# A change to a kernel

A Trainium2 kernel in raw Bass. Each change is traced through the code before it is run; then its result is given, and at the end why.

## The inputs

From the reference program:

~~~python
D_MODEL = 1024
BATCH = 1
SEQ = 512
DEPTH = 1
GRID_W = 64
CTX_LEN = 256
NA_HEADS = 8
NA_HEAD_DIM = 64
NA_WIDTH = NA_HEADS * NA_HEAD_DIM
NA_KH = 8
NA_KW = 16
NA_QB_W = 16
NA_KB_W = NA_QB_W + NA_KW
NA_NCB = GRID_W // NA_QB_W
HG_HEADS = 4
HG_DK = 128
HG_WIDTH = HG_HEADS * HG_DK
HG_CHUNK = 64
MIX_WIDTH = NA_WIDTH + HG_WIDTH
IN_COLS = 3 * NA_WIDTH + 5 * HG_WIDTH
PEER_HEADS = 8
PEER_NKEYS = 128
PEER_EXPERTS = PEER_NKEYS * PEER_NKEYS
PEER_TOPK = 16
PEER_DQ = 256
PEER_BLOCK = 128
N_MOD = 6
EPS = 1e-6
DEPTH_2 = 2
N_MEM = 256
HEAD_DIM = 64
N_MEM_HEADS = 4
MEM_WIDTH = N_MEM_HEADS * HEAD_DIM
CONV_WIDTH = D_MODEL - MEM_WIDTH
CONV_K = 3
N_Q_HEADS = CONV_WIDTH // HEAD_DIM
N_KV_HEADS = 4
GROUP = N_Q_HEADS // N_KV_HEADS
Q_WIDTH = N_Q_HEADS * HEAD_DIM
KV_WIDTH = N_KV_HEADS * HEAD_DIM
A_PROJ = 3 * CONV_WIDTH + MEM_WIDTH
B_PROJ = Q_WIDTH + MEM_WIDTH
WINDOW = 128
BLOCK = 128
REL_BUCKETS = 32
REL_MAX_DIST = 128
N_A = DEPTH_2 // 2
N_B = DEPTH_2 - N_A
def setup_inputs(seed=0):
    out = dict(first_inputs(seed))
    for name, value in second_inputs(seed + 1).items():
        if name != "x":
            out[name + "_2"] = value
    return out
def setup_inputs(seed=0):
    import zlib
    import numpy as np
    out = dict(_drawn_inputs(seed))
    spreads = {}
    factors = {'b_mod': 3.397,
     'norm1': 3.205,
     'na_rpb': 8.0,
     'hg_lb': 3.259,
     'hg_norm': 4.134,
     'kv_norm_2': 6.553,
     'b_sinks_2': 8.0,
     'mem_norm_2': 8.0}
    for name, (base, spread) in spreads.items():
        noise = np.random.default_rng([zlib.crc32(name.encode()), seed]).standard_normal(out[name].shape)
        drawn = base * np.exp(spread * noise) if base else spread * noise
        out[name] = jnp.asarray(drawn.astype(out[name].dtype))
    for name, factor in factors.items():
        out[name] = (out[name] * factor).astype(out[name].dtype)
    return out
~~~

## The kernel

This version passes the check below. Parts that the changes do not touch are left out, as marked.

~~~python
from contextlib import ExitStack
import collections
import math
import numpy as np
import concourse.bass as bass
from concourse import mybir
from concourse.alu_op_type import AluOpType as ALU
ACT = mybir.ActivationFunctionType
AX = mybir.AxisListType
F32 = mybir.dt.float32
F32R = mybir.dt.float32r
U32 = mybir.dt.uint32
ds = bass.ds
P = 128
D, T, L, MEM = 1024, 512, 256, 256
KC = D // P
# ... lines 17 to 27 left out
PE_H, NKEYS, TOPK = 8, 128, 16
KV_H, GROUP, SWA_H = 4, 3, 12
# ... lines 30 to 42 left out
def bucket_starts():
# ... lines 44 to 47 left out
    bucket = np.where(dist < half, dist, np.minimum(far, BUCKETS - 1))
    return [int(np.argmax(bucket >= b)) if (bucket >= b).any() else MAXD for b in range(BUCKETS)] + [MAXD]
class Chain:
    def __init__(self, engine, sem):
        self.engine, self.sem, self.done, self.turn = engine, sem, 0, 0
    def __call__(self, ins):
        self.done = self.done + 1
        ins.then_inc(self.sem, 1)
        self.engine.wait_ge(self.sem, self.turn + self.done)
    def loop(self, i, per):
        self.before, self.per, self.turn, self.done = self.done, per, i * per + self.done, 0
    def end(self, turns):
        assert self.done == self.per, (self.done, self.per)
        self.done, self.turn = self.before + turns * self.per, 0
def program(nc, io, out):
    whole = ExitStack()
    where = {}
    def sb(name, shape, dt=F32, on=whole):
        tensor = on.enter_context(nc.sbuf_tensor(name, shape, dt))
        where[name] = nc.sbuf_base - 4 * math.prod(shape[1:])
        return tensor
    def sem(name):
        return whole.enter_context(nc.semaphore(name))
# ... lines 71 to 89 left out
    w_landed = [sem(f"w_landed{u}") for u in range(SLOTS)]
    mm_done = [sem(f"mm_done{u}") for u in range(SLOTS)]
# ... lines 92 to 94 left out
        sp.nop(nofuse=True)
# ... lines 96 to 106 left out
    hi_ready = [sem(f"hi_ready{u}") for u in range(SPLIT)]
    split_done = [sem(f"split_done{u}") for u in range(SPLIT)]
    rhs_hi_ready, rhs_ready = sem("rhs_hi_ready"), sem("rhs_ready")
# ... lines 110 to 113 left out
        sp.nop(nofuse=True)
# ... lines 115 to 123 left out
    def weights(w, c0, n=P):
        return w[ds(c0, P), :].rearrange("p (k n) -> p k n", n=n)
# ... lines 126 to 128 left out
    with front:
        MODW = 2 * P
        M_FIRST, M_ALL = 8, 6 * D // MODW
        w_hi = sb("fr_w_hi", [P, 3, KC, P], F32R, on=front)
        w_lo = sb("fr_w_lo", [P, 3, KC, P], F32R, on=front)
        x_hi = sb("fr_x_hi", [P, KC, T], F32R, on=front)
# ... lines 135 to 147 left out
        def load_qkv(sp, r):
            for u in range(3):
                load_split(sp, u, r, (wslot[:, u, :, :], weights(io["w_in"], r * P + u * NA_H * DH)))
# ... lines 151 to 153 left out
        first_q, first_z, first_vT = early[:, 0:T], early[:, T:T + T + L], early[:, T + T + L:T + 2 * (T + L)]
        with ExitStack() as local:
# ... lines 156 to 167 left out
            c_rows = sb("na_c_rows", [P, D], on=local)
            rstd_c = sb("na_rstd_c", [P, L], on=local)
            qT = wring[:, 3 * D:4 * D].rearrange("p (a t) -> p a t", a=2)
            kT = wring[:, 4 * D:4 * D + 2 * (T + L)].rearrange("p (a t) -> p a t", a=2)
# ... lines 172 to 176 left out
            def mod_tile(m):
                return (first_ring if m < M_FIRST else later_ring)[m % 4].rearrange("p (k n) -> p k n", n=MODW if m < M_FIRST else D)
            c_in, c_ready, mod_dotted = stage_sem("na_c_in"), stage_sem("na_c_ready"), stage_sem("na_mod_dotted")
            consts_in, x_in, mod_in = sem("consts_in"), [sem(f"x_in{n}") for n in range(3)], [sem(f"mod_in{u}") for u in range(4)]
            padded, silu_ready, x_squared, x_added, x_rooted = [stage_sem(f"na_{x}") for x in ("padded", "silu_ready", "x_squared", "x_added", "x_rooted")]
            mod_used, mod_evac, mod_summed, gained = sem("mod_used"), sem("mod_evac"), sem("mod_summed"), sem("mod_gained")
# ... lines 183 to 227 left out
            with nc.Block() as block:
                @block.sync
                def _(sp):
                    def load_mod(m):
# ... lines 232 to 237 left out
                        src = weights(io["w_mod"], m * P, MODW) if m < M_FIRST else io["w_mod_rows"][(m - M_FIRST) * MODW:(m - M_FIRST + 1) * MODW, :].rearrange("(j p) n -> p j n", p=P)
                        sp.dma_start(mod_tile(m), src).then_inc(mod_in[m % 4], 16)
                    def load_bias(r):
                        if r >= 2:
                            sp.wait_ge(logits, 2 * BLOCKS * (r - 1))
                        sp.dma_start(bias[:, r % 2, 0:ZERO, :], io["na_bias"][r * P:(r + 1) * P, :].rearrange("p (s n) -> p s n", s=ZERO)).then_inc(bias_in[r % 2], 16)
                    sp.dma_start(const[:, :], io["const_small"]).then_inc(consts_in, 16)
                    for half in range(2):
                        sp.dma_start(xT[:, 4 * half:4 * half + 4, :], io["x"][:, half * 4 * T:(half + 1) * 4 * T].rearrange("p (k t) -> p k t", t=T)).then_inc(x_in[half], 16)
                    sp.dma_start(ctxT, io["ctx"].rearrange("p (k t) -> p k t", t=L)).then_inc(x_in[2], 16)
                    sp.dma_start(c_rows[:, :], io["c_row"].broadcast_to([P, D])).then_inc(c_in, 16)
# ... lines 249 to 267 left out
                    for u, column in enumerate(HG_FIRST):
                        load_split(sp, u, PAIRS, (wslot[:, u, :, :], weights(io["w_in"], HG_COL0 + column * HG_WIDTH)))
                    for m in range(19, M_ALL):
                        load_mod(m)
                    for u, column in enumerate((2, 4)):
                        load_split(sp, u, PAIRS + 1, (wslot[:, u, :, :], weights(io["w_in"], HG_COL0 + column * HG_WIDTH)))
# ... lines 274 to 391 left out
                def _(act):
# ... lines 393 to 399 left out
                    def stage(r, j):
# ... lines 401 to 408 left out
                        elif j >= PIECES:
                            dst = {HQ: first_q, HF: first_z[:, 0:T], HFC: first_z[:, T:], HV: first_vT[:, 0:T], HVC: first_vT[:, T:]}[j]
# ... lines 411 to 454 left out
                    act.activation(rstd[:, :], ps[:, 4, :], ACT.Ln, scale=1.0 / D, bias=eps[:, 0:1]).then_inc(x_rooted, 1)
                    act.wait_ge(x_added, KC + 4)
                    act.activation(rstd_c[:, :], ps[:, 5, 0:L], ACT.Ln, scale=1.0 / D, bias=eps[:, 0:1]).then_inc(x_rooted, 1)
# ... lines 458 to 542 left out
                    link(last)
                    full(0)
                    for k in range(2 * KC):
                        if k + 1 < 2 * KC:
                            full(k + 1)
                        low(k)
                    split_lo(dve, parts, 0, 1)
                    split_lo(dve, parts, 1, 1)
                    for n in range(UNITS + 1):
                        if n < UNITS:
                            logit(n)
                        if n:
                            prob(n - 1)
                        split_at(n, lambda u, r: split_lo(dve, parts, u, r))
                        if n > UNITS - 2:
                            split_lo(dve, parts, n - (UNITS - 1), PAIRS + 1)
                        if n == 0:
                            dve.wait_ge(c_ready, 1)
                        if n < M_ALL - M_FIRST:
                            mod_dots(M_FIRST + n)
                    dve.wait_ge(mod_dotted, 2 * (M_ALL - M_FIRST))
                    late, bias_at = mod[:, 2 * M_FIRST:, 0], ROWS_A["b_mod"] + 2 * M_FIRST
                    link(dve.tensor_tensor(late, late, vA[:, bias_at:ROWS_A["b_mod"] + 6 * KC], ALU.add))
                    dve.scalar_tensor_tensor(gain2[:, :], mod[:, 4 * KC:5 * KC, 0], 1.0, vA[:, ROWS_A["norm2"]:ROWS_A["norm2"] + KC], ALU.add, ALU.mult)
            end_ring(3, PAIRS)
            rhs_chunks[0] += 2 * KC
            for u in range(3):
                his[u] += PAIRS
                splits[u] += PAIRS
        def over(holder, name, at, shape):
# ... lines 573 to 578 stand in the diff
        head_rest = sem("wo_head_rest")
        rest_done, rest_added, rest_squared, rest_total, rest_rooted = sem("wo_rest_done"), sem("wo_rest_added"), sem("wo_rest_squared"), sem("wo_rest_total"), sem("wo_rest_rooted")
        def first_sum(n, last=False):
            return ps[:, n // 2, n % 2 * P:(n % 2 + 1) * P] if last else ps[:, n // 4, n % 4 * P:(n % 4 + 1) * P]
        HEAD_BANK, HEAD_SUM = 6, 5
        def out_first(pe, n, chunks):
            for k in chunks:
                mm = pe.matmul(first_sum(n, k == KC - 1), out_w[n][:, k, :], yT[:, k, 0:P], start=k in (0, KC - 1), stop=k >= KC - 2)
            if k >= KC - 2:
                mm.then_inc(out_first_done, 1)
        def add_first(dve, n, last, to):
            dve.scalar_tensor_tensor(to, first_sum(n, last), mod[:, 2 * KC + n, 0:1], x_first[:, n, :], ALU.mult, ALU.add).then_inc(out_first_added, 1)
        def out_rest(pe, n, chunks):
            for k in chunks:
                mm = pe.matmul(ps[:, 4 + n % 4, 0:T - P], out_w[n][:, k, :], yT[:, k, P:], start=k == 0, stop=k == KC - 1)
            if k == KC - 1:
                mm.then_inc(rest_done, 1)
        with ExitStack() as local:
            DIAG = 32
            LAYERS = LEVELS - 1
            FINE = 2
            flat = lambda x: x.rearrange("p a n -> p (a n)")
            cut = flat(xT[:, :, :])[:, 0:LEVELS * T].rearrange("p (l t) -> p l t", t=T)
            next_q = flat(xT[:, :, :])[:, LEVELS * T:]
            z = flat(hT[:, :, :])[:, 0:2 * (T + L)].rearrange("p (d t) -> p d t", d=2)
            f = flat(hT[:, :, :])[:, 2 * (T + L):4 * (T + L)].rearrange("p (d t) -> p d t", d=2)
            kd0 = flat(hT[:, :, :])[:, 4 * (T + L):5 * (T + L)]
            block_ = flat(hT[:, :, :])[:, 5 * (T + L):5 * (T + L) + NCH * DIAG].rearrange("p (c t) -> p c t", t=DIAG)
            q_key = flat(memT[:, :, :])
            q = q_key[:, 0:T]
            key = q_key[:, T:].rearrange("p (d t) -> p d t", d=2)
            b = wring[:, 3 * D:3 * D + 2 * (T + L)].rearrange("p (d t) -> p d t", d=2)
            kdT = wring[:, 3 * D + 2 * (T + L):3 * D + 3 * (T + L)].rearrange("p (t n) -> p t n", n=P)
            vT = wring[:, 3 * D + 3 * (T + L):3 * D + 4 * (T + L)]
# ... lines 613 to 637 left out
            PIECES = 6
            COLUMN = {Q: 0, F0: 1, F1: 2, V: 3, G: 4}
            WEIGHT = {Q: 0, F0: 1, V: 2, F1: 3, G: 4}
            STEPS = 5 * HG_H
            assert tuple(COLUMN[j] for j in (Q, F0, V)) == HG_FIRST
            GROUPS = (range(0, 4), range(4, LEVELS))
            assert CH == P and NA_H * DH // P + HG_H == KC
            def place(n):
                return n % 3, n // 3
            def piece_bank(r, j):
                return 2 * (j % 2) if r == 0 else 0
            def halves(x, n, d):
                half = CH >> (n + 1)
                y = x.rearrange("p (b e j) -> p b e j", e=2, j=half)
                lo, hi = y[:, :, 0, :], y[:, :, 1, :]
                return (hi, lo, lo[:, :, half - 1:half]) if d == 0 else (lo, hi, hi[:, :, 0:1])
            def both(x, n, q_at, k_at):
                half = CH >> (n + 1)
                return bass.AP(x.tensor, x.offset + q_at, [list(x.ap[0]), [k_at - q_at, 2], [2 * half, T // (2 * half)], [1, half]])
            with nc.Block() as block:
                @block.sync
                def _(sp):
                    sp.dma_start(go[:, :, :].rearrange("p a t -> p (a t)"), io["const_go"]).then_inc(go_in, 16)
                    sp.dma_start(pairs[:, :, :].rearrange("p a t -> p (a t)"), io["const_pairs"]).then_inc(masks_in, 16)
                    for r in range(1, HG_H):
                        for j in (Q, F0, V, F1, G):
                            u, t = place(5 * r + WEIGHT[j])
                            load_split(sp, u, t, (wslot[:, u, :, :], weights(io["w_in"], r * DK + HG_COL0 + COLUMN[j] * HG_WIDTH)))
                    for part, u in enumerate((0, 1)):
                        sp.wait_ge(mm_done[u], turns[u] + (STEPS - 1 - u) // 3 + 1)
                        sp.nop(nofuse=True)
# ... lines 669 to 674 stand in the diff
                        sp.dma_start(wslot[:, side, :, :], weights(io["wq"], side * P)).then_inc(w_landed[side], 16)
                @block.tensor
                def _(pe):
                    def piece(r, j):
                        bank = piece_bank(r, j)
                        if r:
                            pe.wait_ge(staged, PIECES * r + j - (j == F0))
                        elif j == VT:
                            pe.wait_ge(staged, V + 1)
                        elif j >= 2:
                            pe.wait_ge(staged, j - 1)
                        if j == VT:
                            for t in range(TT + LT):
                                mm = pe.transpose(ps[:, bank + t // 4, t % 4 * P:(t % 4 + 1) * P], (vT if r else first_vT)[:, t * P:(t + 1) * P], ident[:, :])
                            mm.then_inc(turned_v, 1)
                            return
                        u, t = place(5 * r + WEIGHT[j])
                        pe.wait_ge(split_done[u], splits[u] + t + 1)
                        if r and j == F0:
                            three_pass(pe, ps[:, bank + 1, 0:L], u, c_hi, c_lo)
                            pe.wait_ge(staged, PIECES * r + j)
                        mm = three_pass(pe, ps[:, bank, :], u, x_hi, x_lo)
                        if j in (F1, V) or j == F0 and r == 0:
                            mm = three_pass(pe, ps[:, bank + 1, 0:L], u, c_hi, c_lo)
                        mm.then_inc(mm_done[u], 1)
                    def turn_keys(i, d):
                        pe.wait_ge(kd_ready, 2 * i + d + 1)
                        if i or d:
                            pe.wait_ge(kdT_ready, 2 * i + d)
                        if i and d == 0:
                            pe.wait_ge(head_done, i)
# ... lines 706 to 816 left out
                def _(act):
# ... lines 818 to 853 left out
                    def queries(i):
# ... lines 855 to 858 left out
                        act.activation(q, next_q if i else first_q, ACT.Silu).then_inc(gates, 1)
# ... lines 860 to 1113 left out
        with ExitStack() as local:
            sq_first = sb("wo_sq", [P, KC, P], on=local)
            with nc.Block() as block:
                @block.sync
                def _(sp):
                    sp.dma_start(xT[:, :, P:], io["x"].rearrange("p (k t) -> p k t", t=T)[:, :, P:]).then_inc(x_rest_in, 16)
                    sp.dma_start(memT[:, :, :], io["mem"].rearrange("p (k t) -> p k t", t=MEM)).then_inc(mem_in, 16)
# ... lines 1121 to 1137 left out
                def _(act):
# ... lines 1139 to 1146 left out
                    act.activation(rstd[:, 0:P], ps[:, 7, T - P:], ACT.Ln, scale=1.0 / D, bias=eps[:, 0:1]).then_inc(out_total, 1)
# ... lines 1148 to 1157 left out
    FIRST = 5
    ROUTES = list(range(FIRST, PE_H)) + list(range(FIRST))
    WQ_USES = 1 + PE_H // 2
    def load_wq(sp, pair, it, h):
        for side in range(2):
            u = 2 * pair + side
            load_weights(sp, u, it, (wslot[:, u, :, :], weights(io["wq"], (2 * h + side) * P)))
    n2_scaled, n2_out = sem("n2_scaled"), sem("n2_out")
    local = whole
    RING = 14
    HK = PE_H * TOPK
    GROUPS = 4
    PER = P // GROUPS
    ROUND = PER // 8
    ROUNDS, TOKENS = PER // ROUND, GROUPS * ROUND
    PITCH = PER - ROUND
    ring = sb("pe_ring", [P, RING, D], on=local)
    FIRST_RING, OUT_RING, OUT_FREE = 5, 10, 28
    htok = sb("pe_htok", [P, TT, D], on=local)
    assert where["pe_ring"] + 4 * OUT_RING * D == where["fr_x_lo"] and where["pe_htok"] == where["fr_c_hi"]
    spot = sb("pe_spot", [P, 2, GROUPS, (ROUND + 1) * PER - ROUND], on=local)
    idx = sb("pe_idx", [P, TT, HK], U32, on=local)
    idxf = sb("pe_idxf", [P, 2, HK], on=local)
    vidx = sb("pe_vidx", [P, 2, P], U32, on=local)
    g = sb("pe_g", [P, TT, HK], on=local)
    dots = sb("pe_dots", [P, 2, HK], on=local)
    wgt = sb("pe_wgt", [P, 2, HK], on=local)
    PAIR = 2
    soft = sb("pe_soft", [P, PAIR, TOPK], on=local)
    total = sb("pe_total", [P, PAIR], on=local)
    iota16 = sb("pe_iota16", [P, TOPK + 1], on=local)
    HT = T // 2
    work = sb("la_work", [P, 10 * HT], on=local)
    flat = lambda x: x.rearrange("p a n -> p (a n)")
    s_of = [x.rearrange("p (h s n) -> p h s n", h=PE_H, s=2) for x in
            (work[:, 0:2 * D], flat(yT[:, 0:4, :]), flat(yT[:, 4:8, :]), wring[:, 4 * D:6 * D])]
    ytok = htok[:, 0, :]
    first_keysT = ring[:, FIRST_RING, :].rearrange("p (h s k) -> p h s k", s=2, k=NKEYS)
    dot_tokens = [flat(ps[:, bank:bank + 2, :]) for bank in (0, 4, 6)]
    RAW, BANKS = 5, 3
    parts_hi = sb("la_w_hi", [P, SPLIT, KC, P], F32R, on=local)
    def within(holder, name, at, shape, dt=F32):
        return nc.alloc_sbuf_tensor_at(name, shape, dt, offset=where[holder] + 4 * at)
    qT = within("la_w_hi", "pe_qT", 0, [P, 2, T])
    keysT = within("la_w_hi", "pe_keysT", 2 * T, [P, 2, 2, NKEYS])
    STAIR = 8
    CAND = TOPK + 7 * STAIR + 8
    cand = within("la_w_hi", "pe_cand", 3 * T, [P, PAIR, CAND])
    place_t, place_e, place_d = [within("la_w_hi", f"pe_place_{x}", 3 * T + PAIR * CAND + n * PAIR * TOPK, [P, PAIR, TOPK]) for n, x in enumerate("ted")]
    match = within("la_w_hi", "pe_match", 4 * T, [P, 2, PAIR * TOPK, TOPK])
    top, itopf, placef = [within("la_w_hi", f"pe_{x}", 6 * T + n * 64, [P, 2, PAIR, TOPK]) for n, x in enumerate(("top", "itopf", "placef"))]
    itop, place = [within("la_w_hi", f"pe_{x}", 6 * T + n * 64, [P, 2, PAIR, TOPK], U32) for n, x in ((3, "itop"), (4, "place"))]
    picked = within("la_w_hi", "pe_picked", 6 * T + 5 * 64, [P, 2, PAIR * TOPK])
    best, pos = within("la_w_hi", "pe_best", 6 * T + 6 * 64, [P, PAIR, TOPK]), within("la_w_hi", "pe_pos", 6 * T + 6 * 64 + 32, [P, PAIR, TOPK], U32)
    h_hi, h_lo, b_hi, b_lo = [within(holder, f"la_{x}", at, [P, KC, HT], F32R) for holder, x, at in
                              (("hT", "h_hi", 0), ("hT", "h_lo", KC * HT), ("yT", "b_hi", 0), ("yT", "b_lo", KC * HT))]
    w_raw, w_lo = within("wring", "la_w_raw", 0, [P, RAW, KC, P]), within("wring", "la_w_lo", 0, [P, RAW, KC, P], F32R)
    q_near, q_far = wring[:, 5 * D:6 * D].rearrange("p (i n) -> p i n", n=HT), htok[:, 1, :].rearrange("p (i n) -> p i n", n=HT)
    kT = sb("la_k", [P, KV_H // 2, T], on=local)
    v = sb("la_v", [P, KV_H // 2, TT, P], on=local)
    area = lambda at, n: work[:, at * HT:(at + n) * HT].rearrange("p (i n) -> p i n", n=HT)
    spare = lambda at, n: flat(ring)[:, at * HT:(at + n) * HT].rearrange("p (i n) -> p i n", n=HT)
    s_atts = [x.rearrange("p (u b) n -> p u b n", b=2) for x in (area(0, 6), spare(12, 6))]
    pTs = [x.rearrange("p (u b) n -> p u (b n)", b=2) for x in (area(6, 4), spare(18, 4))]
    v_raws = [area(4, 2), spare(22, 2)]
    biases = [within("hT", "sw_bias", 0, [P, SWA_H, 2 * P]), spare(0, SWA_H)]
    u_cv, made_cv, taps_cv, y_cv, out_cv = area(0, 2), area(2, 1), area(3, 2), area(5, 1), area(6, 2)
    gated = sb("la_gated", [P, 2 + HT], on=local)
    g_ff, up_ff, silu_ff, hid_ff = area(0, 2), area(2, 2), area(4, 2), area(6, 2)
    o_fins = [spare(28, KC), area(0, KC)]
    sqr1, total1 = spare(24, 2), spare(26, 1)[:, 0, :]
    SQR = 2
    sqr = sb("la_sqr", [P, SQR, HT], on=local)
    rstd2 = sb("la_rstd2", [P, HT], on=local)
    carry = sb("la_carry", [P, CONV // P, 2], on=local)
# ... lines 1233 to 1240 stand in the diff
                                                              sem("pe_vidx_turned"), sem("pe_vidx_ready"))
    dot_done, gelu_done, wgt_done, wgt_turned, spot_ready, v_used = (sem("pe_dot_done"), sem("pe_gelu_done"), sem("pe_wgt_done"), sem("pe_wgt_turned"),
                                                               sem("pe_spot_ready"), sem("pe_v_used"))
    y_out, y_turned, y_added, y_squared, y_summed = sem("pe_y_out"), sem("pe_y_turned"), sem("pe_y_added"), sem("pe_y_squared"), sem("pe_y_summed")
    st_landed, st_hi, st_lo, st_used = [sem(f"st_landed{u}") for u in range(RAW)], sem("st_hi"), sem("st_lo"), sem("st_used")
    st_free = [sem(f"st_free{u}") for u in range(7)]
    x_scaled, sq_done, ss_added, rooted, h_hi_in, h_lo_in, b_hi_in, b_lo_in = (sem("la_x_scaled"), sem("la_sq_done"), sem("la_ss_added"), sem("la_rooted"),
                                                                      sem("la_h_hi_in"), sem("la_h_lo_in"), sem("la_b_hi_in"), sem("la_b_lo_in"))
    cv_made, silu_done, hid_done, v_turned, v_ready, bias_in = (sem("cv_made"), sem("ff_silu_done"), sem("ff_hid_done"), sem("sw_v_turned"),
                                                          sem("sw_v_ready"), sem("sw_bias_in"))
    at_first, at_scored, at_logits, at_exps, at_probs, at_turned, at_pT, at_weighed = [sem(f"at_{x}") for x in
                                                                            ("first", "scored", "logits", "exps", "probs", "turned", "pT", "weighed")]
    sq1_done, sq1_added, ss1_done = sem("la_sq1_done"), sem("la_sq1_added"), sem("la_ss1_done")
    o_ready, o_stored, la_v, la_a = sem("la_o_ready"), sem("la_o_stored"), sem("la_v_chain"), sem("la_a_chain")
    mem_tiles = [(layer * 4 + side * 2 + pair) * P for side in range(2) for layer in range(2) for pair in range(2)]
    UNITS = [[[0], [1], [2, 3], [4, 5], [6, 7]]] + [[[0, 1], [2, 3], [4, 5], [6, 7]]] * (TT - 1)
    COUNTED = [sum(len(u) for u in UNITS[:t]) for t in range(TT + 1)]
    UNIT_U = 2 * TOPK
    GROUPS_U, GROUP_U, GROUP_V = 7, 8, 10
    EARLY, HEAD, IN_PSUM = GROUPS_U * GROUP_U, 26, 8
    AHEAD, STEP, LAG = 14, 3, 5
    TURN_AT, SUM_AT, SQUARES_AT = (96, 84), (16, 32), 60
    def gathers():
        v_next = P - 4 * UNIT_U // 2 - 3 * 12
        for j in range(P):
            yield "u", 0, j
        for j in range(v_next):
            yield "v", 0, j
        for j in range(P):
            yield "u", 1, j
# ... lines 1271 to 1301 left out
    assert len(TURN) == 2 * TT * P
# ... lines 1303 to 1313 left out
    row_spaces = ([ring[:, k, :] for k in range(RING)] + [within("hT", f"pe_more{k}", k * D, [P, D])[:, :] for k in range(4)]
                  + [kT[:, :, :].rearrange("p a n -> p (a n)"), v[:, :, :, :].rearrange("p c t n -> p (c t n)"), htok[:, 2, :], htok[:, 3, :]])
    land = [sem(f"pe_land{k}") for k in range(len(row_spaces))]
    def slots_of_gathers():
        free, uses, plan = collections.deque((k, None) for k in [*range(FIRST_RING), *range(FIRST_RING + 1, OUT_RING), FIRST_RING]), [0] * len(row_spaces), []
# ... lines 1319 to 1322 left out
            slot, was = free.popleft()
            while slot >= RING and n >= MORE[slot - RING][1]:
                slot, was = free.popleft()
            uses[slot] += 1
            plan.append((slot, uses[slot], was))
            free.append((slot, n))
        return plan
    GATHERS = slots_of_gathers()
    def row(n):
        return row_spaces[GATHERS[n][0]]
    def landed_row(eng, n):
        slot, uses, _ = GATHERS[n]
        eng.wait_ge(land[slot], 16 * uses)
    def used_before(n):
        kinds = [kind for kind, _, _ in ORDER[:n]]
        return kinds.count("u"), kinds.count("v")
    def rows_left(eng, n):
        dotted, summed = used_before(n)
        eng.wait_ge(dot_done, dotted)
        eng.wait_ge(v_used, summed)
    def runs_of(t):
        runs = [[0]]
        for j in range(1, P):
            if TURN["v", t, j] == TURN["v", t, j - 1] + 1 and len(runs[-1]) < GROUPS:
                runs[-1].append(j)
            else:
                runs.append([j])
        return runs
    def sum_bank(t, half):
        return 0 if t == 3 and half else 2
    def first_weights(h, side):
        if h < 2 or h == 4:
            return wslot[:, 2 * min(h, 2) + side, :, :]
        return ring[:, FIRST_RING + 1 + 2 * (h - 2) + side, :].rearrange("p (k n) -> p k n", n=P)
    def first_q_of(h, side):
        return ps[:, 2 + side, 0:P]
    def first_s_of(h, side):
        return ps[:, 2 + side, P:2 * P]
    def routed(eng, t, h):
        eng.wait_ge(idx_ready, COUNTED[t] + [h in u for u in UNITS[t]].index(True) + 1)
    class Beside:
        def __init__(self, *lines):
            self.tick, self.lines = 0, [[next(steps), steps] for steps in lines]
        def until(self, at):
            while self.lines:
                line = min(self.lines, key=lambda x: x[0])
                if line[0] > at:
                    return
                line[0] = next(line[1], None)
                if line[0] is None:
                    self.lines.remove(line)
        def __call__(self, share=1):
            self.tick += share
            self.until(self.tick * LAST / (TICKS - KC))
        def rest(self):
            self.until(1e9)
    CT = CONV // P
    PAIRS = 2
    FF_GROUPS = [range(0, 7), range(7, 14), range(14, FT)]
    FF_STEPS = []
    for at, group in enumerate(FF_GROUPS):
        FF_STEPS += [("in", f) for f in group[at > 0:]]
        FF_STEPS += [("in", f) for f in FF_GROUPS[at + 1][:1]] if at + 1 < len(FF_GROUPS) else []
        FF_STEPS += [("out", group)]
    N_FF = 2 * FT + KC * len(FF_GROUPS)
    MEM_UNITS, SWA_UNITS = 2 * PAIRS, SWA_H
    AT_MIX, AT_OUT0, AT_FF0 = 0, 3 * CT + PAIRS, 3 * CT + PAIRS + KC
# ... lines 1390 to 1430 left out
    OUT_ORDER = [[list(range(KC)), [CT, CT + 1] + list(range(CT))],
                 [[0, 1, 2, 6, 3, 7, 4, 5], [CT, CT + 1] + list(range(CT))]]
    def out_chunk(p, block_, c):
        return b_chunks(p, 2 * block_) + (KC if block_ else 0) + OUT_ORDER[p][block_].index(c)
    def b_chunks(p, stage):
        per = [CT + PAIRS, FT, KC + SWA_H // 2 + PAIRS, FT]
        return p * sum(per) + sum(per[:stage])
    def q_of(i):
        return q_near[:, i, :] if i < 4 else q_far[:, i - 4, :]
    def units_of(p, block_):
        mem = [(True, pr, tt) for pr in range(PAIRS) for tt in range(2)]
        return mem if block_ == 0 else mem + [(False, i, tt) for i in range(SWA_H // 2) for tt in range(2)]
    def unit_base(p, block_):
        return p * UNITS_ALL + block_ * MEM_UNITS
    def blocks_of(p, unit):
        mem, i, tt = unit
        return (0, 1) if mem or 2 * p + tt else (1,)
    def kv_chunks(p, i):
        return (range(2 * i, min(2 * i + 2, KC)) if p else range(i, min(i + 1, KC)))
    def rooted_at(p, norm):
        return [(0, -1), (0, 0), (0, 1), (0, 2), (0, 3), (1, -1), (1, 0), (0, 4), (1, 1), (1, 2), (1, 3), (1, 4)].index((p, norm)) + 1
    def h_chunks(p, norm):
        return (p * 4 + norm) * KC
    with nc.Block() as block:
        @block.sync
        def _(sp):
            def load_keys(parity, h):
                sp.dma_start(keysT[:, parity, :, :], io["keys"][h * P:(h + 1) * P, :].rearrange("p (s k) -> p s k", s=2)).then_inc(keys_in, 16)
            load_keys(0, 0)
            load_wq(sp, 1, 0, 1)
# ... lines 1461 to 1470 stand in the diff
                if i < 2:
                    sp.wait_ge(first_scored, i + 1)
                else:
                    sp.wait_ge(scored, i - 1)
                load_keys(i % 2, h)
            for n, c0 in enumerate(mem_tiles):
                load_weights(sp, n % 4, WQ_USES + n // 4, (wslot[:, n % 4, :, :], weights(io["mem_kv"], c0)))
            def tile(n, w, c0, nk=KC):
                if n >= RAW:
                    sp.wait_ge(st_used, n - RAW + 1)
                elif n < 4:
                    sp.wait_ge(mm_done[n], turns[n] + WQ_USES + len(mem_tiles) // 4)
                else:
                    routed(sp, TT - 1, PE_H - 1)
                sp.nop(nofuse=True)
                sp.dma_start(raw(n, nk), weights(w, c0)).then_inc(st_landed[n % RAW], 16)
            def ff_tiles(n, layer):
                for kind, which in FF_STEPS:
                    if kind == "in":
                        tile(n, io["gate"], (layer * FT + which) * P)
                        tile(n + 1, io["up"], (layer * FT + which) * P)
                        n += 2
                    else:
                        down = io["down"][layer * D:(layer + 1) * D, which[0] * P:(which[-1] + 1) * P]
                        for j in range(KC):
                            tile(n, down, j * P, len(which))
                            n += 1
            def store(p, k):
                sp.wait_ge(o_ready, p * KC + k + 1)
                sp.dma_start(out[k * P:(k + 1) * P, p * HT:(p + 1) * HT], o_fins[p][:, k, :]).then_inc(o_stored, 16)
            for p in range(2):
                n = p * PRODUCTS
                for pr in range(PAIRS):
                    tile(n, io["a_in"], (3 * CT + pr) * P)
                    n += 1
                for i in range(CT):
                    for c in (i, 2 * CT + i, CT + i):
                        tile(n, io["a_in"], c * P)
                        n += 1
                for j in range(KC):
                    tile(n, io["a_out"], j * P)
# ... lines 1512 to 1517 left out
                if p:
# ... lines 1519 to 1521 left out
                    sp.dma_start(biases[1], io["swa_bias"].rearrange("p (h n) -> p h n", h=SWA_H)).then_inc(bias_in, 16)
                for kind, i in QKV[p]:
                    tile(n, io["b_q"] if kind == "q" else io["w_kv"], (i + 2 * (kind == "v")) * P)
                    n += 1
                if p == 0:
                    sp.wait_ge(st_used, AT_KV)
                    sp.nop(nofuse=True)
                    sp.dma_start(biases[0][:, :, :], io["swa_bias"].rearrange("p (h n) -> p h n", h=SWA_H)).then_inc(bias_in, 16)
                for j in range(KC):
                    tile(n, io["b_out"], j * P)
# ... lines 1532 to 1537 left out
        def _(pool):
            def slot_free(n):
# ... lines 1540 to 1542 left out
                    pool.wait_ge(dot_done if kind == "u" else v_used, t * P + j + 1)
                elif n and RING <= slot < RING + 4:
                    pool.wait_ge(s_ready, PE_H)
                    pool.wait_ge(h_left, TT - 1)
                elif OUT_RING <= slot < RING:
                    pool.wait_ge(rest_done, KC)
                elif slot == FIRST_RING:
                    pool.wait_ge(first_scored, FIRST)
                elif FIRST_RING < slot < OUT_RING:
                    pool.wait_ge(first_q, 2 * ((slot - FIRST_RING + 1) // 2))
                elif n and slot >= RING + 6:
                    pool.wait_ge(dot_done, (slot - RING - 3) * HK)
            pool.memset(spot[:, :, :, :], 0.0).then_inc(spot_clear, 1)
            for n, (kind, t, j) in enumerate(gathers()):
                slot_free(n)
                if kind == "u":
                    if j % TOPK == 0:
                        routed(pool, t, j // TOPK)
                    pool.nop(nofuse=True)
                    pool.indirect_dma_start(row(n), None, io["u"], bass.IndirectOffsetOnAxis(idx[:, t, j:j + 1], 0)).then_inc(land[GATHERS[n][0]], 16)
                else:
                    if j == 0:
                        pool.wait_ge(vidx_ready, t + 1)
                    pool.nop(nofuse=True)
                    at = token(j)
                    pool.indirect_dma_start(row(n), None, io["v"], bass.IndirectOffsetOnAxis(vidx[:, t % 2, at:at + 1], 0)).then_inc(land[GATHERS[n][0]], 16)
        @block.tensor
        def _(pe):
            def first_query(h):
                if h < 2:
# ... lines 1573 to 1579 stand in the diff
                    if h == 0:
                        pe.wait_ge(n2_out, k + 1)
                    for side in range(2):
                        mm = pe.matmul(first_q_of(h, side), first_weights(h, side)[:, k, :], hT[:, k, 0:P], start=k == 0, stop=k == KC - 1)
                        if k == KC - 1 and h < 2:
                            mm.then_inc(mm_done[2 * h + side], 1)
                        elif k == KC - 1:
                            mm.then_inc(first_q, 1)
            def first_score(h):
# ... lines 1589 to 1595 stand in the diff
                    mm = pe.matmul(first_s_of(h, side), qT[:, side, h % 2 * P:(h % 2 + 1) * P], keys, start=True, stop=True)
                mm.then_inc(first_scored, 1)
            def add_rest_square(n):
                if n == 0:
                    pe.wait_ge(first_s, FIRST)
                pe.wait_ge(rest_squared, n + 1)
                mm = pe.matmul(ps[:, 3, 0:T - P], ones[:, :], hT[:, n, P:], start=n == 0, stop=n == KC - 1)
                if n == KC - 1:
                    mm.then_inc(rest_total, 1)
            def add_mem_squares(first):
                if first == 0:
                    pe.wait_ge(first_s, FIRST)
                for g in (first, first + 1):
                    pe.wait_ge(mem_squared, g + 1)
                    for half in range(2):
                        mm = pe.matmul(ps[:, 2, 0:MEM], ones[:, :], mem_sq[g % 2][:, half * MEM:(half + 1) * MEM], start=g + half == 0, stop=g + half == 4)
                    mm.then_inc(mem_summed, 1)
            def route(i, h):
                col0 = P if h < FIRST else 0
                if i:
                    pe.wait_ge(q_ready, 2 * i)
                for side in range(2):
                    weights_in(pe, 2 * (i % 2) + side, 1 + i // 2)
                for side in range(2):
                    u = 2 * (i % 2) + side
                    for k in range(KC):
                        if i == 0:
                            pe.wait_ge(n2_out, KC + k + 1)
                        mm = pe.matmul(ps[:, 4 + side, col0:], wslot[:, u, k, :], hT[:, k, col0:], start=k == 0, stop=k == KC - 1)
                    mm.then_inc(mm_done[u], 1)
# ... lines 1626 to 1761 left out
            def attention(p, block_, n, midway=lambda s: None):
                units, base = units_of(p, block_), unit_base(p, block_)
                s_att, pT, out_bank = s_atts[p], pTs[p], out_banks[p]
                def score(u):
# ... lines 1766 to 1774 left out
                    for b in range(2):
                        rows = slice(64 * b, 64 * b + 64)
                        if mem:
                            keys = mem_kv[rows, block_, i * MEM:(i + 1) * MEM]
                        else:
                            now = 2 * p + tt
                            keys = kT[rows, i // GROUP, (now - 1 + blocks[0]) * P:(now + 1) * P]
                        if b:
                            pe.wait_ge(at_first, base + u + 1)
                        mm = pe.matmul(score_bank(p, u)[:, b * HT + blocks[0] * P:(b + 1) * HT], q[rows, tt * P:(tt + 1) * P], keys, start=True, stop=True)
# ... lines 1785 to 2014 left out
        def _(act):
            link = Chain(act, la_a)
            def route(i, h):
                col0 = P if h < FIRST else 0
                for side in range(2):
# ... lines 2020 to 2023 left out
                    else:
                        act.wait_ge(first_scored, FIRST)
# ... lines 2026 to 2031 left out
            def first_out(h):
                if h >= 2:
                    act.wait_ge(first_scored, h - 1)
                for side in range(2):
                    if h < 2:
                        projected(act, 2 * h + side, 0)
                    else:
                        act.wait_ge(first_q, 2 * (h - 2) + side + 1)
                    act.activation(qT[:, side, h % 2 * P:(h % 2 + 1) * P], first_q_of(h, side), ACT.Copy).then_inc(first_q_out, 1)
            def first_left(h):
                act.wait_ge(first_scored, h + 1)
                for side in range(2):
                    last = act.activation(s_of[0][:, h, side, :], first_s_of(h, side), ACT.Copy)
                last.then_inc(first_s, 1)
# ... lines 2046 to 2054 left out
            def rest_roots():
                act.wait_ge(mem_summed, 4)
                act.activation(rstd2[:, :], ps[:, 2, 0:MEM], ACT.Ln, scale=1.0 / D, bias=eps[:, 1:2]).then_inc(rest_rooted, 1)
                act.wait_ge(rest_total, 1)
                act.activation(rstd[:, P:], ps[:, 3, 0:T - P], ACT.Ln, scale=1.0 / D, bias=eps[:, 0:1]).then_inc(rest_rooted, 1)
# ... lines 2060 to 2078 left out
            def place_weights(t, r):
                act.wait_ge(wgt_turned, t + 1)
                if t == 0 and r == 0:
                    act.wait_ge(spot_clear, 1)
# ... lines 2083 to 2129 left out
            def root(p, norm):
# ... lines 2131 to 2138 left out
                link(act.activation(rstd[:, cols], bank, ACT.Ln, scale=1.0 / D, bias=eps[:, e:e + 1]))
# ... lines 2140 to 2321 left out
            for h in range(2, FIRST):
# ... lines 2323 to 2391 left out
        def _(dve):
            link = Chain(dve, pe_v)
            def best_keys(t, heads):
                n = len(heads)
                for h in heads:
                    if t == 0 and h < FIRST:
                        dve.wait_ge(first_s, h + 1)
# ... lines 2399 to 2438 left out
            def experts(t, u, heads):
# ... lines 2440 to 2461 left out
                dve.scalar_tensor_tensor(idx[:, t, cols], picked[:, 0, 0:n * TOPK], float(NKEYS), picked[:, 1, 0:n * TOPK], ALU.mult, ALU.add)
                if t >= 2:
                    dve.wait_ge(vidx_turned, t - 1)
                dve.scalar_tensor_tensor(idxf[:, t % 2, cols], picked[:, 0, 0:n * TOPK], float(NKEYS), picked[:, 1, 0:n * TOPK], ALU.mult, ALU.add).then_inc(idx_ready, 1)
# ... lines 2466 to 2888 left out
def na_bias_table(rpb):
# ... lines 2890 to 2893 left out
    for b in (0, 1, NA_NB - 1):
# ... lines 2895 to 2898 left out
        at.append([np.where(inside, h * NDR * NDC + entry, rpb.size) for h in range(NA_H)])
    at = np.asarray(at).reshape(3, NA_H // 2, 2, P, NA_KH * 2 * NA_KW).transpose(1, 3, 2, 0, 4)
    return padded[at].reshape(NA_H // 2 * P, -1)
def swa_bias_table(rel):
# ... lines 2903 to 2907 left out
    at = np.stack([np.where(inside, bucket * SWA_H + h, rel.size) for h in range(SWA_H)], 1)
# ... lines 2909 to 2913 left out
def layout(inputs):
# ... lines 2915 to 2919 left out
    out = {
# ... lines 2921 to 2927 left out
        "w_mod": tiled(a["w_mod"][0][:, :2 * D], 2 * P), "w_mod_rows": a["w_mod"][0][:, 2 * D:].T, "c_row": a["c"].reshape(1, D), "w_in": tiled(a["w_in"][0]), "w_out": tiled(a["w_out"][0]),
        "na_bias": na_bias_table(a["na_rpb"][0]), "swa_bias": swa_bias_table(a["rel_bias_2"]),
        "wq": tiled(a["peer_wq"][0]), "keys": a["peer_keys"][0].transpose(0, 3, 1, 2).reshape(PE_H * DK, 2 * NKEYS), "u": a["peer_u"][0], "v": a["peer_v"][0],
# ... lines 2931 to 2937 left out
def kernel(**inputs):
# ... lines 2939 to 2941 left out
    arrays, io = {}, {}
    for name, a in layout(inputs).items():
        arrays[f"in_{name}"] = a
        io[name] = nc.dram_tensor(f"in_{name}", a.shape, mybir.dt.from_np(a.dtype), kind="ExternalInput").ap()
    out = nc.dram_tensor("out", (D, T), F32, kind="ExternalOutput").ap()
    program(nc, io, out)
    r = run_bass_kernel_spmd(nc, [arrays], core_ids=[0])
    return np.ascontiguousarray(r.results[0]["out"].reshape(D, T).T).reshape(1, T, D)
~~~

## The check

Each version is built for the chip and then run in the instruction-level simulator with its race detector on. The run must end, and the outputs must be finite and agree with the reference within bounds. A version can fail by a data race, a semaphore race, a deadlock, NaN or inf, wrong values, a read of memory that it has not written, or a refusal by the build. The simulator fills memory that was never written with NaN and refuses most reads of bytes that still belong to an earlier tile. The race detector takes semaphore waits and drains, with what follows from them, as order. Queue order serves between TensorE's matmuls and transposes, except in the row-tile case below; on another engine it does not order a compute instruction's write after an earlier compute instruction's read, whatever the distance. It also counts as data races, when nothing orders them, two engines on one PSUM bank and 32-partition quadrant, reads included; two matmuls from different row tiles of one tiling mode into one bank and quadrant; and two Pool instructions in which different Q7 cores both read or both write the same 16 partitions, the cores being counted from each operand's start partition. A wait on an engine's compute instruction covers its earlier compute instructions. Most reads of SBUF or PSUM bytes last written under another tensor's name are refused, padding included.

## Change 1, to the kernel above

~~~diff
--- before.py
+++ after.py
@@ -573,6 +573,9 @@
             return nc.alloc_sbuf_tensor_at(name, shape, F32, offset=where[holder] + 4 * at)
         out_w = [over("fr_c_hi", f"wo_w{n}", n * D, [P, KC, P]) for n in range(4)] + [over("fr_x_lo", f"wo_w{n}", (n - 4) * D, [P, KC, P]) for n in range(4, KC)]
         x_first = over("fr_w_lo", "wo_x_first", D, [P, KC, P])
+        ahead_w = [over("fr_x_hi", f"wo_wq{n}", n * D, [P, KC, P]) for n in range(4)]
+        ahead_keys = over("fr_w_lo", "wo_keys", 2 * D, [P, 3, 2, NKEYS])
+        first_ahead = sem("wo_first_ahead")
         assert where["fr_c_lo"] == where["fr_c_hi"] + 4 * 2 * D
         out_in, x_first_in, x_rest_in, mem_in = [sem("wo_in0"), sem("wo_in1")], sem("wo_x_first_in"), sem("wo_x_rest_in"), sem("wo_mem_in")
         out_first_done, out_first_added, out_squared, out_total = sem("wo_first_done"), sem("wo_first_added"), sem("wo_squared"), sem("wo_total")
@@ -669,6 +672,10 @@
                         for n in range(4 * part, 4 * part + 4):
                             sp.dma_start(out_w[n][:, :, :], weights(io["w_out"], n * P)).then_inc(out_in[part], 16)
                     sp.dma_start(x_first[:, :, :], io["x"].rearrange("p (k t) -> p k t", t=T)[:, :, 0:P]).then_inc(x_first_in, 16)
+                    for n in range(4):
+                        sp.dma_start(ahead_w[n][:, :, :], weights(io["wq"], (4 + n) * P)).then_inc(first_ahead, 16)
+                    for n in range(3):
+                        sp.dma_start(ahead_keys[:, n, :, :], io["keys"][(2 + n) * P:(3 + n) * P, :].rearrange("p (s k) -> p s k", s=2)).then_inc(first_ahead, 16)
                     for side in range(2):
                         sp.wait_ge(split_done[side], splits[side] + (STEPS - 1 - side) // 3 + 1)
                         sp.nop(nofuse=True)
@@ -1233,8 +1240,9 @@
     mx, nmx, es, den, rden = [sb(f"la_{x}", [P, 3, 2], on=local) for x in ("mx", "nmx", "es", "den", "rden")]
     mem_sq = [sqr[:, :, :].rearrange("p s n -> p (s n)"), work[:, 8 * HT:10 * HT]]
     mem_squared, mem_summed, mem_scaled = sem("mem_squared"), sem("mem_summed"), sem("mem_scaled")
-    first_w = [sem(f"pe_first_w{h}") for h in range(2, FIRST)]
-    first_keys, first_q, first_q_out, first_scored, first_s, spot_clear = [sem(f"pe_{x}") for x in ("first_keys", "first_q", "first_q_out", "first_scored", "first_s", "spot_clear")]
+    first_w = sem("pe_first_w")
+    assert FIRST == 5 and where["pe_ring"] + 4 * (FIRST_RING + 1) * D == where["fr_x_hi"] and where["pe_ring"] + 4 * FIRST_RING * D == where["fr_w_lo"] + 4 * 2 * D
+    first_q, first_q_out, first_scored, first_s, spot_clear = [sem(f"pe_{x}") for x in ("first_q", "first_q_out", "first_scored", "first_s", "spot_clear")]
     keys_in, q_ready, scored, s_ready, h_turned, h_left, mem_left, tokens_in, iota_in = (sem("pe_keys_in"), sem("pe_q_ready"), sem("pe_scored"), sem("pe_s_ready"),
                                                                       sem("pe_h_turned"), sem("pe_h_left"), sem("pe_mem_left"), sem("pe_tokens_in"), sem("pe_iota_in"))
     soft_arg, soft_exp, idx_ready, pe_v, vidx_turned, vidx_ready = (sem("pe_soft_arg"), sem("pe_soft_exp"), sem("pe_idx_ready"), sem("pe_chain"),
@@ -1461,10 +1469,9 @@
             sp.dma_start(iota16[:, :], io["const_iota16"]).then_inc(iota_in, 16)
             sp.wait_ge(keys_in, 16)
             load_keys(1, 1)
-            for h in range(2, FIRST):
-                for side in range(2):
-                    sp.dma_start(first_weights(h, side), weights(io["wq"], (2 * h + side) * P)).then_inc(first_w[h - 2], 16)
-                sp.dma_start(first_keysT[:, h - 2, :, :], io["keys"][h * P:(h + 1) * P, :].rearrange("p (s k) -> p s k", s=2)).then_inc(first_keys, 16)
+            h = FIRST - 1
+            for side in range(2):
+                sp.dma_start(first_weights(h, side), weights(io["wq"], (2 * h + side) * P)).then_inc(first_w, 16)
             for i, h in enumerate(ROUTES):
                 load_wq(sp, i % 2, 1 + i // 2, h)
                 sp.wait_ge(keys_in, 16 * (i + 2))
@@ -1573,7 +1580,9 @@
                     for side in range(2):
                         weights_in(pe, 2 * h + side, 0)
                 else:
-                    pe.wait_ge(first_w[h - 2], 32)
+                    pe.wait_ge(first_ahead, 16 * 7)
+                    if h == FIRST - 1:
+                        pe.wait_ge(first_w, 32)
                 if h:
                     pe.wait_ge(first_s, h)
                 for k in range(KC):
@@ -1589,7 +1598,7 @@
                 if h < 2:
                     pe.wait_ge(keys_in, 16 * (h + 1))
                 else:
-                    pe.wait_ge(first_keys, 16 * (FIRST - 2))
+                    pe.wait_ge(first_ahead, 16 * 7)
                 for side in range(2):
                     pe.wait_ge(first_q_out, 2 * h + side + 1)
                     keys = keysT[:, h, side, :] if h < 2 else first_keysT[:, h - 2, side, :]
~~~

### Trace

1. The diff, hunk by hunk.
- Hunk 1 adds `ahead_w` (four F32 tensors `wo_wq0..3`, [P, 8, 128], over `fr_x_hi`), `ahead_keys` (`wo_keys`, [P, 3, 2, 128], over `fr_w_lo` at 2·D) and the semaphore `first_ahead`.
- Hunk 2 adds seven SP DMAs in the HG block, each adding 16 to `first_ahead`.
- Hunk 3 turns three `first_w` semaphores into one, drops `first_keys` and adds an address assert.
- Hunk 4 keeps only the two head-4 weight loads in the last block.
- Hunk 5: `first_query` waits `first_ahead` ≥ 112 for h ≥ 2, and `first_w` ≥ 32 for h = 4.
- Hunk 6: `first_score` waits `first_ahead` ≥ 112 for h ≥ 2.

2. Does the new assert hold? Counts are in 4-byte words per partition, D = 1024. `w_lo` is 3·8·128 = 3072 words and `x_hi` is 8·512 = 4096 words, allocated one after the other: `fr_x_hi` = `fr_w_lo` + 3D.
The existing assert gives `pe_ring` + 10D = `fr_x_lo`. The allocation of `fr_x_lo` is left out. If it follows `x_hi` directly, `fr_x_hi` = ring + 6D and `fr_w_lo` = ring + 3D.
The new assert wants ring + 6D = `fr_x_hi` and ring + 5D = `fr_w_lo` + 2D. Both match that layout, and the second follows from the first by the printed sizes. As a cross-check, the ring then ends at ring + 14D = `fr_x_lo` + 4096 words, where `pe_htok` sits on `fr_c_hi`. A build refusal here is unlikely.

3. Do the new tensors fit, and are the DMAs legal? `ahead_w[n]` takes words n·1024 to (n+1)·1024 of `fr_x_hi`, 4096 in all, exactly the holder. `ahead_keys` takes 768 words from 2048 to 2816 of `fr_w_lo`. `x_first` takes 1024 to 2048, so they do not overlap. Source and destination are both F32, so no cast is asked of the SP queue. The semaphore count goes from four (`first_w` ×3, `first_keys`) to two.

4. Are the values the ones the readers expect? For h = 2, `first_weights` gives ring slot 6 + side; for h = 3, slot 8 + side. The old loads put `wq` tile 2h + side there: tiles 4, 5, 6, 7 in slots 6, 7, 8, 9. New: `ahead_w[n]` is slot 6 + n and receives tile 4 + n, the same map.
`first_keysT` is slot 5 viewed as (h, s, k), with 256 words per head. `ahead_keys[:, n]` lies at slot 5 + 256n and receives keys of head 2 + n, read as `first_keysT[:, h - 2]`. For h = 4 that is words 512 to 768. The bytes agree.

5. Are the new writes ordered after the last reads of `x_hi` and `w_lo`? The readers are the `three_pass` calls in `piece`. SP waits `mm_done[u]` ≥ `turns[u] + (STEPS - 1 - u) // 3 + 1` for u = 0 and 1, with STEPS = 20: turns + 7 in both cases.
`place(n)` = (n % 3, n // 3). The last weight is n = 19, u = 1, t = 6, piece G of r = 3; n = 18 is u = 0, t = 6, piece F1; n = 17 is u = 2, t = 5, piece V.
`ahead_w` overwrites `x_hi`, read by every piece. `ahead_keys` overwrites `w_lo[:, 2]`, last read by V of r = 3. The order of pieces on PE is left out. The SP load order is `(Q, F0, V, F1, G)` and the slots cycle in that order, so V comes before G if PE follows it. The Trainium skill, "TensorE: Matmul & The Clock Gate", states that matmuls start and end in program order, and the check lets a wait on a compute instruction cover the engine's earlier compute instructions. The wait on `mm_done[1]` at turns + 7, followed by `sp.nop(nofuse=True)`, stands before all seven new DMAs. Under that piece order it closes the write-after-read on `x_hi` and on `w_lo[:, 2]`. The DVE write of `w_lo[:, 2]` precedes V through `pe.wait_ge(split_done[u], ...)`.

6. Is `first_ahead` free of a semaphore race? Seven DMAs add 7·16 = 112, and both waits ask for 112, the full sum. The Trainium skill, "DMA: Bandwidth & Descriptors", warns that a shared semaphore can meet a partial count early; only the total is used here, so all seven have landed. `first_w` gets 2·16 = 32 and the wait is 32. No increment depends on PE's later progress: the DMAs need only `mm_done` counts from the HG block. No cycle arises.

7. What goes with the removed block? It held no waits, only DMAs. The head-4 loads go to `wslot[:, 4 + side]` at the same queue position, after `sp.wait_ge(keys_in, 16)` and `load_keys(1, 1)`. The pool gathers into slots 5 to 9 still wait `first_scored` ≥ 5 and `first_q` ≥ 2·((slot − 4) // 2): 2 for slots 6 and 7, 4 for slots 8 and 9. `first_q` reaches 2 after h = 2 and 4 after h = 3, each behind the wait on 112. Those overwrites stay ordered.

8. Under which name are the bytes written, and under which are they read? The removed lines wrote through `first_weights(h, side)`, for heads 2 and 3 a view of `ring`, and through `first_keysT`, also a view of `ring`, the tensor `pe_ring`. The new lines write through `wo_wq0..3` and `wo_keys`, separate tensors made by `nc.alloc_sbuf_tensor_at`.
The readers are unchanged:
`pe.matmul(first_q_of(h, side), first_weights(h, side)[:, k, :], hT[:, k, 0:P], ...)`, where `first_weights` returns `ring[:, FIRST_RING + 1 + 2 * (h - 2) + side, :]`, and
`keys = keysT[:, h, side, :] if h < 2 else first_keysT[:, h - 2, side, :]`.
By hand: h = 0 and h = 1 read `wslot`. At h = 2, k = 0, side 0 the matmul reads `ring[:, 6, 0:128]`, bytes last written as `wo_wq0`.

9. Does anything write slot 6 as `pe_ring` before that read? The printed writers of `ring` slots 5 to 9 are the pool gathers. For slot 6 `slot_free` waits `first_q` ≥ 2, which follows the very matmuls in question. For slot 5 it waits `first_scored` ≥ 5, after the last read of `first_keysT`. The `spare` areas belong to the later stage; a write there ahead of the read would destroy the weights. Compare `out_w`, which is written and read as `out_w[n]`, and `x_first`, likewise; the new tensors have no reader under their own names. The check refuses most reads of bytes last written under another tensor's name, so this matmul's read is refused. The same holds for slots 7, 8, 9 and for `first_keysT` in `first_score(2)`.

10. Weighing. Addresses, values and semaphore totals close on printed lines; the assert and the write-after-read on `x_hi` and on `w_lo[:, 2]` rest partly on lines left out, but agree with what is printed. The name mismatch is certain on every schedule: the first matmul of `first_query(2)` reads `pe_ring` bytes that `wo_wq0` owns. The forecast is a refused read of memory holding another tensor's data, ahead of the merely possible race or assert failure.

Verdict before the run: it reads memory that it has not written, or goes out of bounds (chance of passing: 7 in 100).

### Result

The version read memory that it had not written, or went out of bounds.

~~~text
RuntimeError: Attempt to read data for sbuf tensor pe_ring (id: 60) accessed memory that's potentially conflicting with
  - wo_wq0_2173 (line 573, 
~~~

## Trying a fix

Step 8 found this: the message, cut after "line 573,", names reader `pe_ring` and owner `wo_wq0`, made by `over`. Both readers must use the loaded tensors: `first_weights` for heads 2 and 3, and `first_keysT`, which has the same slip. Head 4 already matches through `wslot`.

~~~diff
--- before.py
+++ after.py
@@ -1200,5 +1200,5 @@
             (work[:, 0:2 * D], flat(yT[:, 0:4, :]), flat(yT[:, 4:8, :]), wring[:, 4 * D:6 * D])]
     ytok = htok[:, 0, :]
-    first_keysT = ring[:, FIRST_RING, :].rearrange("p (h s k) -> p h s k", s=2, k=NKEYS)
+    first_keysT = ahead_keys
     dot_tokens = [flat(ps[:, bank:bank + 2, :]) for bank in (0, 4, 6)]
     RAW, BANKS = 5, 3
@@ -1362,5 +1362,5 @@
         if h < 2 or h == 4:
             return wslot[:, 2 * min(h, 2) + side, :, :]
-        return ring[:, FIRST_RING + 1 + 2 * (h - 2) + side, :].rearrange("p (k n) -> p k n", n=P)
+        return ahead_w[2 * (h - 2) + side]
     def first_q_of(h, side):
         return ps[:, 2 + side, 0:P]
~~~

Heads 2 and 3 now read `wo_wq0..3` and `wo_keys` under the names that the DMAs wrote, with the same shapes, addresses and values. The waits on 112 precede the reads, and the gathers that reuse the bytes still wait for `first_q` and `first_scored`. No space or count changes. The remaining risk is a race on `x_hi` or `w_lo` hidden so far, which depends on left-out piece order. A pass is likely. Chance of passing: 85 in 100.

The patched version passed the check.

The run confirms that the readers in `first_weights` and `first_keysT` now match the names that the DMAs wrote; it tested both edits together, so neither is proven alone, and the patched version was not run on a chip. Addresses, values and waits are as before, so the patch only quiets the check. It gives up nothing of the change. The DMAs of the HG block could not simply write through `ring`, because `pe_ring` is allocated after that block. Only the weights of head 4 matched already: its keys are read as `first_keysT[:, 2]`, so they needed the patch too.

## Why change 1 failed

The deciding rule is the check's: most reads of bytes last written under another tensor's name are refused, a matmul's read of its operands among them. Before the change the removed DMAs protected these reads, since they wrote through `first_weights(h, side)` and `first_keysT`, that is as `pe_ring`. By the code, the read follows `pe.wait_ge(first_ahead, 16 * 7)` at the asserted addresses, so only the checker objects (not run on a chip).

The trace in hindsight. The forecast was right. Steps 8 and 9 decided it and hold. Step 2 rested on the left-out allocation of `fr_x_lo`; the run got past the build, so the assert holds. Step 5 rested on the left-out order of pieces on PE; the patched version keeps those DMAs and waits and passes, so the race detector accepts the overwrites of `x_hi` and `w_lo[:, 2]`. Step 5 also says that every piece reads `x_hi`; piece `VT` only transposes and does not, which leaves the result of that step as it is. The refusals that step 9 forecast for slots 7 to 9 and `first_keysT` are not shown by a run, since the printed part of the message names only `wo_wq0` and the patch changed all these reads at once.

To carry over. When a load is moved into another tensor over the same bytes, list every read that comes before those bytes are written again, and check that it reads under the name the DMA writes; equal addresses do not satisfy the check.
